# A change to a kernel

A Trainium2 kernel in raw Bass. Each change is traced through the code before it is run; then its result is given, and at the end why.

## The inputs

From the reference program:

~~~python
D_MODEL = 1024
BATCH = 1
SEQ = 512
DEPTH = 2
GRID_W = 64
CTX_LEN = 256
HEAD_DIM = 64
ROPE_THETA = 10000.0
Q_BLOCK = 128
EPS = 1e-6
GLA_HEADS = 4
GLA_DK = 32
GLA_DV = 64
GLA_WIDTH = GLA_HEADS * GLA_DV
GLA_GATE_RANK = 16
GLA_GATE_NORM = 16.0
GLA_CHUNK = 64
MLA_HEADS = 6
MLA_NOPE = 64
MLA_ROPE = 32
MLA_V = 64
MLA_Q_LORA = 256
MLA_KV_LORA = 256
MLA_WIDTH = MLA_HEADS * MLA_V
GQA_HEADS = 6
GQA_KV_HEADS = 2
GQA_GROUP = GQA_HEADS // GQA_KV_HEADS
GQA_WIDTH = GQA_HEADS * HEAD_DIM
D_MIX = GLA_WIDTH + MLA_WIDTH + GQA_WIDTH
GLA_COLS = (GLA_HEADS * GLA_DK, GLA_HEADS * GLA_DK, GLA_WIDTH, GLA_WIDTH, 2 * GLA_GATE_RANK)
MLA_COLS = (MLA_Q_LORA, MLA_KV_LORA, MLA_ROPE, MLA_WIDTH)
GQA_COLS = (GQA_HEADS * HEAD_DIM, GQA_KV_HEADS * HEAD_DIM, GQA_KV_HEADS * HEAD_DIM, GQA_WIDTH)
IN_COLS = GLA_COLS + MLA_COLS + GQA_COLS
D_IN = sum(IN_COLS)
kernel_name = 'hybrid_gla_mla_gqa_diffusion_trunk'
_drawn_inputs = setup_inputs
def setup_inputs(seed: int = 0) -> dict:
    key = jax.random.key(seed)
    ks = jax.random.split(key, 24)
    f32 = jnp.float32
    L = DEPTH
    def nrm(k, shape, s):
        return jax.random.normal(k, shape, f32) * s
    def gain(k, shape):
        return 1.0 + 0.02 * jax.random.normal(k, shape, f32)
    return {
        'x': nrm(ks[0], (BATCH, SEQ, D_MODEL), 1.0),
        'c': nrm(ks[1], (BATCH, D_MODEL), 1.0),
        'ctx': nrm(ks[2], (BATCH, CTX_LEN, D_MODEL), 1.0),
        'c_ctx': nrm(ks[3], (D_MODEL,), 1.0),
        'norm_w': gain(ks[4], (L, D_MODEL)),
        'w_mod': nrm(ks[5], (L, D_MODEL, 3 * D_MODEL), D_MODEL ** -0.5),
        'b_mod': nrm(ks[6], (L, 3 * D_MODEL), 0.01),
        'w_in': nrm(ks[7], (L, D_MODEL, D_IN), D_MODEL ** -0.5),
        'gla_w_a_fwd': nrm(ks[8], (L, GLA_GATE_RANK, GLA_HEADS * GLA_DK), GLA_GATE_RANK ** -0.5),
        'gla_b_a_fwd': nrm(ks[9], (L, GLA_HEADS * GLA_DK), 0.1),
        'gla_w_a_bwd': nrm(ks[10], (L, GLA_GATE_RANK, GLA_HEADS * GLA_DK), GLA_GATE_RANK ** -0.5),
        'gla_b_a_bwd': nrm(ks[11], (L, GLA_HEADS * GLA_DK), 0.1),
        'gla_norm_w': gain(ks[12], (L, GLA_DV)),
        'mla_q_norm_w': gain(ks[13], (L, MLA_Q_LORA)),
        'mla_w_uq': nrm(ks[14], (L, MLA_Q_LORA, MLA_HEADS * (MLA_NOPE + MLA_ROPE)), MLA_Q_LORA ** -0.5),
        'mla_kv_norm_w': gain(ks[15], (L, MLA_KV_LORA)),
        'mla_w_ukv': nrm(ks[16], (L, MLA_KV_LORA, MLA_HEADS * (MLA_NOPE + MLA_V)), MLA_KV_LORA ** -0.5),
        'gqa_q_norm_w': gain(ks[17], (L, HEAD_DIM)),
        'gqa_k_norm_w': gain(ks[18], (L, HEAD_DIM)),
        'w_out': nrm(ks[19], (L, D_MIX, D_MODEL), D_MIX ** -0.5),
        'final_norm_w': gain(ks[20], (D_MODEL,)),
    }
def setup_inputs(seed=0):
    import zlib
    import numpy as np
    out = dict(_drawn_inputs(seed))
    spreads = {}
    factors = {'norm_w': 4.242,
     'b_mod': 3.903,
     'gla_b_a_fwd': 3.726,
     'gla_b_a_bwd': 4.498,
     'gla_norm_w': 8.0,
     'mla_q_norm_w': 8.0,
     'mla_kv_norm_w': 8.0,
     'gqa_q_norm_w': 8.0,
     'gqa_k_norm_w': 8.0,
     'final_norm_w': 2.947}
    for name, (base, spread) in spreads.items():
        noise = np.random.default_rng([zlib.crc32(name.encode()), seed]).standard_normal(out[name].shape)
        drawn = base * np.exp(spread * noise) if base else spread * noise
        out[name] = jnp.asarray(drawn.astype(out[name].dtype))
    for name, factor in factors.items():
        out[name] = (out[name] * factor).astype(out[name].dtype)
    return out
~~~

## The kernel

This version passes the check below. Parts that the changes do not touch are left out, as marked.

~~~python
from contextlib import ExitStack
import numpy as np
import concourse.bass as bass
from concourse import mybir
ALU = mybir.AluOpType
ACT = mybir.ActivationFunctionType
F32 = mybir.dt.float32
F32R = mybir.dt.float32r
BF16 = mybir.dt.bfloat16
I32 = mybir.dt.int32
AX = mybir.AxisListType.X
P = 128
DEPTH = 2
D = 1024
KD = D // P
NC_TOK, NL_TOK = 256, 512
T = NC_TOK + NL_TOK
TILES = T // P
CTX, LAT = (0, NC_TOK), (NC_TOK, NL_TOK)
EPS = 1e-6
GLA_H, GLA_DK, GLA_DV, CHUNK, RANK = 4, 32, 64, 64, 16
NCHUNK = T // CHUNK
MLA_H, NOPE, ROPE, LORA = 6, 64, 32, 256
GQA_H, HD = 6, 64
MLA_SCALE = (NOPE + ROPE) ** -0.5
GQA_SCALE = HD ** -0.5
GLA_Q, GLA_K, GLA_V, GLA_Z, GLA_A = 0, 128, 256, 512, 768
MLA_CQ, MLA_CKV, MLA_KR, MLA_Z = 800, 1056, 1312, 1344
GQA_Q, GQA_K, GQA_V, GQA_Z = 1728, 2112, 2240, 2368
V_C, V_CC, V_NORM, V_BMOD, V_MQ, V_MKV, V_GBF, V_GBB, V_GN, V_QN, V_KN, V_ROWS = \
# ... lines 31 to 37 stand in the diff
       "z5", "ds1", "z6", "z7"]
UNITS = [("small", 0, ((0, GLA_A, 32), (32, GLA_A, 32), (64, MLA_KR, 32)))] + \
    [(name, slot, ((0, col, P),)) for name, slot, col in (
        ("cq0", 1, MLA_CQ), ("cq1", 2, MLA_CQ + P), ("ckv0", 3, MLA_CKV), ("ckv1", 0, MLA_CKV + P),
        ("gq0", 1, GQA_Q), ("gq1", 2, GQA_Q + P), ("gq2", 3, GQA_Q + 2 * P), ("gk", 1, GQA_K),
        ("glaq", 2, GLA_Q), ("glak", 3, GLA_K), ("tok", 0, GLA_V), ("tok", 1, GLA_V + P), ("tok", 2, GQA_V),
# ... lines 44 to 49 stand in the diff
    query = name[0] == "z" or name in ("cq0", "cq1", "gq0", "gq1", "gq2", "glaq", "q")
    return [LAT] if layer == DEPTH - 1 and query else [CTX, LAT]
def norm_chunk(item, name, layer):
    c = CTX if item[-1] == "c" else LAT
    return [c] if c in chunks_of(name, layer) else []
def gss_order(layer):
    return [(int(item[3]), c) for item in SEQ if item[:3] == "gss"
            for c in norm_chunk(item, ("gq0", "gq1", "gq2", "gk")[int(item[3])], layer)]
def out_tiles(layer):
    return list(range(2, TILES)) if layer == DEPTH - 1 else list(range(TILES))
def mod_of_head(l, h):
    if 1 <= h <= 4 and l + 1 < DEPTH:
        return "mod", l + 1, h - 1
    if h in (7, 8):
        return "mod", l, h - 3
# ... lines 65 to 71 stand in the diff
def unit_read(l, u):
# ... lines 73 to 86 stand in the diff
        self.before = before
        self.sems, self.count, self.mark = {}, {}, {}
        self.order, self.freed = [], {}
        self.pv_order, self.pv_freed = [], {}
    def sem(self, stage):
        if stage not in self.sems:
            self.sems[stage] = self.ctx.enter_context(self.nc.semaphore(stage))
            self.count[stage] = 0
        return self.sems[stage]
    def up(self, stage, *step, by=1):
        s = self.sem(stage)
        self.count[stage] += by
        self.mark[(stage, step)] = self.count[stage]
        return s, by
    def dma(self, stage, *step):
        return self.up(stage, *step, by=16)
    def at(self, stage, *step):
        return self.sem(stage), self.before.mark[(stage, step)] if self.before else 1
    def let_go(self, group, stage, *step):
        self.freed.setdefault(group, []).append((stage, step))
    def bank(self, group):
        return self.before.order.index(group) % RING if self.before else 0
def build(nc, tally, a, out):
    up, dma, at, let_go = tally.up, tally.dma, tally.at, tally.let_go
    with ExitStack() as ctx:
        tally.ctx, tally.nc = ctx, nc
        def sb(name, shape, dt=F32):
            return ctx.enter_context(nc.sbuf_tensor(name, shape, dt))
# ... lines 115 to 119 left out
        pv_banks = [ctx.enter_context(nc.psum_tensor(f"pv{i}", [P, 512], F32)) for i in range(2)]
        def ps(*group):
            return banks[tally.bank(group)]
        hA, y_hi = twice("hA", [P, KD * T])
        hT = hA[:].rearrange("p (k t) -> p k t", k=KD)
# ... lines 125 to 133 left out
        W, w_lo = twice("W", [P, 2, KD, 512])
        XA = sb("XA", [P, TILES * D])
        X = XA[:].rearrange("p (t n) -> p t n", t=TILES)
# ... lines 137 to 144 left out
        xn = YA[:].rearrange("p (t n) -> p t n", t=TILES)
        Y = YA[:].rearrange("p (k t) -> p k t", k=KD)
        glaqk, glaqk_parts = twice("glaqk", [P, 2, T])
        small = sb("small", [P, T])
        cqkv = sb("cqkv", [P, 4, T])
        CQ = cqkv[:].rearrange("p f t -> p (f t)")
        gate = CQ[:, 0:2048].rearrange("p (s n) -> p s n", s=2)
        fnw = CQ[:, 2048:3072]
        gqk, gqk_parts = twice("gqk", [P, 4, T])
        glav, glav_parts = twice("glav", [P, TILES, 256])
# ... lines 155 to 160 stand in the diff
        tz = sb("tz", [P, 2, 512])
        rt = sb("rt", [P, 2, 512])
        cumA = sb("cumA", [P, 2 * T])
        cum = [cumA[:, d * T:(d + 1) * T] for d in range(2)]
        brow = cumA[:, 0:1024].rearrange("p (b n) -> p b n", b=2)
        modrow = cumA[:, 1024:1536]
        w_units = W[:].rearrange("p a k n -> p (a k n)").rearrange("p (b s k n) -> p b s k n", b=2, s=4, k=KD)
        w_unit_parts = w_lo[:].rearrange("p a k n -> p (a k n)").rearrange("p (b s k n) -> p b s k n", b=2, s=4, k=KD)
        h_f32 = XA[:].rearrange("p (k t) -> p k t", k=KD)
# ... lines 170 to 173 left out
        ident, blk, perm = con[:, C_ID:C_ID + P], con[:, C_BLK:C_BLK + P], con[:, C_PERM:C_PERM + P]
# ... lines 175 to 182 left out
        vt = sb("vt", [P, V_ROWS])
        vth = sb("vth", [P, V_ROWS])
        ct = sb("ct", [P, 2, 16])
        sc = sb("sc", [P, KD, 32])
        modc = sb("modc", [P, 16, 2])
        mA = sb("mA", [P, KD, 2])
        mB = sb("mB", [P, KD, 2])
        ssx = sb("ssx", [P, TILES])
        rx = sb("rx", [P, TILES])
        dec = sb("dec", [P, 2, NCHUNK])
        on = sq[:, 0, :].rearrange("p (b c) -> p b c", b=2)
# ... lines 194 to 202 left out
        h_hi = y_hi
        h_lo = [h_low[:, k, :] for k in range(5)] + [rounded[:, k, :] for k in range(2)] + [y_lo[:, KD - 1, :]]
# ... lines 205 to 212 left out
        def chunk_order(d):
            nctx = NC_TOK // CHUNK
            if d == 0:
                return list(range(NCHUNK))
            return list(range(nctx - 1, -1, -1)) + list(range(NCHUNK - 1, nctx - 1, -1))
        def lat_of(l):
            return slice(NC_TOK, T) if l == DEPTH - 1 else slice(0, T)
        def pv_index(l, h, q0):
            if l == 0:
                return 2 * h + (q0 > 0)
# ... lines 223 to 228 stand in the diff
            if u == per - 1:
                return "pv_filled", l, h, 256
            if l < DEPTH - 1 and u == 1:
                return "pv_filled", l, h, 0
            return "prob_used", l, slot
        block = ctx.enter_context(nc.Block())
        @block.sync
        def _(sp):
            def block_dma(i):
                kind, l, b = W_SEQ[i]
                if i >= 2:
                    sp.wait_ge(*at("filled", "block", i - 2))
                if i in AFTER_IN:
                    sp.wait_ge(*at("filled", "F", AFTER_IN[i], "z7", LAT))
# ... lines 243 to 255 stand in the diff
                    sp.dma_start(w_units[:, 0, slot, :, o:o + n], src[:, :, c:c + n])\
# ... lines 257 to 263 stand in the diff
            rows(V_BMOD, 48, a["b_mod"].rearrange("l (k p) -> (l k) p", p=P))
            rows(V_MQ, 4, a["mla_q_norm_w"].rearrange("l (k p) -> (l k) p", p=P))
            rows(V_MKV, 4, a["mla_kv_norm_w"].rearrange("l (k p) -> (l k) p", p=P))
            rows(V_GBF, 2, a["gla_b_a_fwd"])
            rows(V_GBB, 2, a["gla_b_a_bwd"])
            for r, name in ((V_GN, "gla_norm_w"), (V_QN, "gqa_q_norm_w"), (V_KN, "gqa_k_norm_w")):
                for half in range(2):
                    sp.dma_start(vec[r:r + 2, half * 64:half * 64 + 64], a[name]).then_inc(*dma("vec_in"))
# ... lines 272 to 283 stand in the diff
        @block.gpsimd
        def _(pool):
            pool.memset(ones[:], 1.0).then_inc(*up("pool_init"))
            pool.memset(eps[:], EPS).then_inc(*up("pool_init"))
            pool.memset(sc[:], 0.0).then_inc(*up("pool_init", "sc"))
# ... lines 289 to 293 left out
            def round_k(l, h):
                pool.wait_ge(*at("k_in", l, h, LAT))
# ... lines 296 to 301 left out
            def layer_weights(l):
                pool.wait_ge(*at("pool_init", "wa"))
                if l:
                    pool.wait_ge(*at("filled", "ga", l - 1, 1, LAT))
                    pool.wait_ge(*at("filled", "sc", l - 1, heads[-1], 256, TILES - 1))
                pool.dma_start(wa[0:RANK, 0, :], a["gla_w_a_fwd"][l]).then_inc(*dma("wa_in", l))
                pool.dma_start(wa[RANK:2 * RANK, 1, :], a["gla_w_a_bwd"][l]).then_inc(*dma("wa_in", l))
                for f in range(2):
                    pool.dma_start(wuq[:, f, :, 0:96], a["mla_w_uq"][l, f * P:(f + 1) * P, :].rearrange(
                        "p (h c) -> p h c", h=MLA_H)).then_inc(*dma("wu_in", l))
# ... lines 312 to 314 left out
            for l in range(DEPTH):
# ... lines 316 to 378 left out
                if l == 0:
                    for t in range(TILES):
                        src = a["ctx"][0, t * P:(t + 1) * P, :] if t < 2 else a["x"][0, (t - 2) * P:(t - 1) * P, :]
                        pool.dma_start(X[:, t, :], src).then_inc(*dma("x_back", l))
                else:
                    pool.wait_ge(*at("x_saved", l - 1))
                    for t in range(2, TILES):
                        pool.dma_start(X[:, t, :], x_dram[(t - 2) * P:(t - 1) * P, :]).then_inc(*dma("x_back", l))
                if l == DEPTH - 1:
                    pool.dma_start(fnw, a["final_norm_w"].partition_broadcast(P)).then_inc(*dma("fnw_in"))
                if l < DEPTH - 1:
                    layer_weights(l + 1)
                    for t in range(2, TILES):
                        pool.wait_ge(*at("resid", l, t, 1))
                        pool.dma_start(x_dram[(t - 2) * P:(t - 1) * P, :], X[:, t, :]).then_inc(*dma("x_saved", l))
            for t in range(2, TILES):
                pool.wait_ge(*at("final", t))
                pool.dma_start(out[0, (t - 2) * P:(t - 1) * P, :], X[:, t, :]).then_inc(*dma("stored"))
            pool.wait_ge(*at("stored"))
        @block.scalar
        def _(act):
            act.wait_ge(*at("vec_turned"))
            act.activation(ct[:, 0, :], vt[:, 0:16], ACT.Tanh, scale=0.5).then_inc(*up("cond_tanh"))
            act.preload_act_table_set("natural_log_exp_and_others")
            def mod_rows(l, b):
                if b < 4:
# ... lines 405 to 411 stand in the diff
                        act.wait_ge(*at("filled", "gate", l, b - 4, s))
                        act.activation(gate[:, s, 512 * (b - 4):512 * (b - 3)], ps("gate", l, b - 4, s)[:],
                                       ACT.Copy).then_inc(*up("gate_row", l, b - 4, s))
                        let_go(("gate", l, b - 4, s), "gate_row", l, b - 4, s)
            def rms(stage, group, n, scale, *key):
                act.wait_ge(*at("filled", *group))
                act.activation(rs[:, 0:n], ps(*group)[:, 0:n], ACT.Ln, bias=eps[:, 0:1], scale=scale)\
                    .then_inc(*up(stage + "_ln", *key))
                let_go(group, stage + "_ln", *key)
                act.wait_ge(*at(stage + "_ln", *key))
# ... lines 422 to 433 stand in the diff
                    act.wait_ge(*at("x_sq", l, t))
                    act.activation(rx[:, t:t + 1], ssx[:, t:t + 1], ACT.Ln, bias=eps[:, 0:1],
                                   scale=1.0 / D).then_inc(*up("x_ln", l, t))
                    act.wait_ge(*at("x_ln", l, t))
                    act.activation(rx[:, t:t + 1], rx[:, t:t + 1], ACT.Exp, scale=-0.5)\
# ... lines 439 to 471 stand in the diff
                        unit_high(u)
                    if item in ("small", "glaq", "glak"):
                        for c in chunks_of(item, l):
                            act.wait_ge(*at("filled", "F", l, item, c))
                            dst = small[:] if item == "small" else glaqk[:, item == "glak", :]
                            act.activation(dst[:, c[0]:sum(c)], ps("F", l, item, c)[:, 0:c[1]], ACT.Copy)\
                                .then_inc(*up("act_proj", l, item, c))
                            let_go(("F", l, item, c), "act_proj", l, item, c)
                    elif item[0] == "z":
                        for c in chunks_of(item, l):
                            act.wait_ge(*at("filled", "F", l, item, c))
                            if zi >= 2:
                                act.wait_ge(*at("zgate", l, zi - 2))
                            act.activation(tz[:, zi % 2, 0:c[1]], ps("F", l, item, c)[:, 0:c[1]], ACT.Tanh,
                                           scale=0.5).then_inc(*up("ztanh", l, zi))
                            zi += 1
                    elif item[:3] == "tok":
                        for t in [int(item[3])]:
                            act.wait_ge(*at("filled", "tok", l, t))
                            act.activation(glav[:, t, :], ps("tok", l, t)[:, 0:256], ACT.Copy)\
                                .then_inc(*up("glav", l, t))
                    elif item == "ga":
                        for d in range(2):
                            col = (V_GBF, V_GBB)[d] + l
                            for c in (CTX, LAT):
                                act.wait_ge(*at("filled", "ga", l, d, c))
                                act.activation(kd[d][:, c[0]:sum(c)], ps("ga", l, d, c)[:, 0:c[1]], ACT.Abs,
                                               bias=vt[:, col:col + 1]).then_inc(*up("g_abs", l, d, c))
# ... lines 500 to 661 left out
                        act.activation(prob[slot % 4][:, 0:nq], ps("sc", l, h, q0, kt)[:, 0:nq], ACT.Exp,
                                       scale=MLA_SCALE if h < MLA_H else GQA_SCALE)\
# ... lines 664 to 699 left out
        def _(dve):
            dve.wait_ge(*at("filled", "vec"))
            dve.tensor_copy(vt[:], ps("vec")[:, 0:V_ROWS]).then_inc(*up("vec_turned"))
            let_go(("vec",), "vec_turned")
            dve.wait_ge(*at("vec_turned"))
            dve.tensor_scalar(vth[:], vt[:], 0.5, None, ALU.mult).then_inc(*up("vec_half"))
# ... lines 706 to 708 left out
            dve.scalar_tensor_tensor(out=sc[:, :, 0:2].rearrange("p k s -> p s k"),
                                     in0=ct[:, 0, :].rearrange("p (s k) -> p s k", s=2), scalar=1.0,
                                     in1=vth[:, 0:16].rearrange("p (s k) -> p s k", s=2),
                                     op0=ALU.add, op1=ALU.mult).then_inc(*up("cond_silu"))
# ... lines 713 to 757 stand in the diff
                    dve.tensor_tensor(h_lo[k], h_f32[:, k, :], h_hi[:, k, :].bitcast(F32), ALU.subtract)\
                        .then_inc(*up("h_split", l, k))
                def unit_low(u):
                    slot = UNITS[u][1]
# ... lines 762 to 769 stand in the diff
                        unit_low(u)
                    if item == "small":
                        dve.wait_ge(*at("act_proj", l, "small", LAT))
                        dve.wait_ge(*at("con_in"))
                        lat = slice(256, T)
                        dve.tensor_tensor(rt[64:96, 0, :], small[96:128, lat], tabm[96:128, :], ALU.mult)\
# ... lines 776 to 781 left out
                    elif item in ("cq0", "cq1", "ckv0", "ckv1", "gq0", "gq1", "gq2", "gk"):
                        i = ("cq0", "cq1", "ckv0", "ckv1", "gq0", "gq1", "gq2", "gk").index(item)
                        for c in chunks_of(item, l):
                            dve.wait_ge(*at("filled", "F", l, item, c))
                            dst = cqkv[:, i, :] if i < 4 else gqk[:, i - 4, :]
                            dve.tensor_copy(dst[:, c[0]:sum(c)], ps("F", l, item, c)[:, 0:c[1]])\
                                .then_inc(*up("dve_proj", l, item, c))
                            let_go(("F", l, item, c), "dve_proj", l, item, c)
                    elif item[0] == "z":
                        for c in chunks_of(item, l):
                            dve.wait_ge(*at("ztanh", l, zi))
                            dve.scalar_tensor_tensor(out=Y[:, int(item[1]), c[0]:sum(c)],
                                                     in0=tz[:, zi % 2, 0:c[1]], scalar=1.0,
                                                     in1=ps("F", l, item, c)[:, 0:c[1]], op0=ALU.add,
                                                     op1=ALU.mult).then_inc(*up("zgate", l, zi))
                            let_go(("F", l, item, c), "zgate", l, zi)
                            zi += 1
                    elif item[:3] == "tok":
                        for t in [int(item[3])]:
                            dve.wait_ge(*at("glav", l, t))
                            src = ps("tok", l, t)[:, 256:384].rearrange("p (g v) -> p g v", g=2)
# ... lines 803 to 811 left out
                                dve.tensor_scalar(qd[d][:, c[0]:sum(c)], ps("ga", l, d, c)[:, 0:c[1]],
                                                  vt[:, col:col + 1], 0.0, ALU.add, ALU.min)\
# ... lines 814 to 1017 left out
                    dve.tensor_tensor(modrow, ps("mod", l, b)[:], brow[:, b - 4, :], ALU.add)\
# ... lines 1019 to 1068 left out
                for n in range(2):
                    for t in out_tiles(l):
# ... lines 1071 to 1081 left out
                        dve.tensor_tensor(xs, xs, rt[:, i % 2, :], ALU.add).then_inc(*up("resid", l, t, n))
# ... lines 1083 to 1087 left out
        def _(pe):
            def open_(*group):
                tally.order.append(group)
                i = len(tally.order) - 1
                if tally.before and i >= RING:
                    for stage, step in tally.before.freed[tally.before.order[i - RING]]:
                        pe.wait_ge(*at(stage, *step))
                return banks[i % RING]
            def close(mm, *group):
                mm.then_inc(*up("filled", *group))
                mm_group[0] = group
            mm_group = [None]
            def block_done(i):
                tally.mark[("filled", ("block", i))] = tally.count["filled"]
            def block_wait(i):
                pe.wait_ge(*at(f"w_half{i % 2}", i))
            pe.wait_ge(*at("vec_in"))
            pe.wait_ge(*at("ident_in"))
# ... lines 1106 to 1124 stand in the diff
                    close(mm, "modT", l, b)
                else:
                    for s in range(2):
# ... lines 1128 to 1139 stand in the diff
                            pe.wait_ge(*at("xhat", l, t))
                            mm = pe.transpose(p[:, P * j:P * j + P], xn[:, t, P * k:P * k + P], ident)
                        close(mm, "xT", l, k, part)
                for item in SEQ:
                    if item[:3] == "tok":
                        for t in [int(item[3])]:
                            p = open_("tok", l, t)
                            if t == 0:
                                pe.wait_ge(*at("w_split", l, UNIT_OF["tok"] + 2))
                            high, low = (w_unit_parts[:, b, 0:3] for b in (1, 0))
                            tok = slice(t * P, (t + 1) * P)
                            o = p[:, 0:384].rearrange("p (s n) -> p s n", s=3)
                            for k in range(KD):
                                pe.matmul(o, h_hi[:, k, tok], high[:, :, k, :], start=(k == 0), stop=False)
                                pe.matmul(o, h_hi[:, k, tok], low[:, :, k, :], start=False, stop=False)
# ... lines 1155 to 1173 stand in the diff
                        for d in range(2):
                            for c in (CTX, LAT):
                                p = open_("ga", l, d, c)
                                close(pe.matmul(p[:, 0:c[1]], wa[:, d, :], small[0:32, c[0]:sum(c)], start=True,
                                                stop=True), "ga", l, d, c)
                    elif item[:2] == "ss":
                        j = int(item[2])
                        for c in norm_chunk(item, "q" if j == 0 else "kv", l):
                            p = open_("ss", l, j, c)
                            pe.wait_ge(*at("lora_sq", l, j, c))
                            for f in range(2):
                                mm = pe.matmul(p[:, 0:c[1]], ones[:], sq[:, f, 0:c[1]], start=(f == 0), stop=(f == 1))
                            close(mm, "ss", l, j, c)
                    elif item[:3] == "gss":
                        i = int(item[3])
                        for c in norm_chunk(item, ("gq0", "gq1", "gq2", "gk")[i], l):
                            p = open_("gss", l, i, c)
                            pe.wait_ge(*at("gqa_sq", l, i, c))
                            half = gss_order(l).index((i, c)) % 2
                            close(pe.matmul(p[:, 0:c[1]], blk, sq[:, half, 0:c[1]], start=True, stop=True),
                                  "gss", l, i, c)
                    elif item[:4] == "rope":
                        i = int(item[4])
                        p = open_("rope", l, i)
                        pe.wait_ge(*at("gqa_norm", l, i, LAT))
                        close(pe.matmul(p[:], perm, gqk[:, i, 256:T], start=True, stop=True), "rope", l, i)
                    elif item == "kdT":
                        for d in range(2):
                            pe.wait_ge(*at("gla_kd", l, d))
                            for half in range(2):
                                p = open_("kdT", l, d, half)
                                for j in range(3):
                                    t = 3 * half + j
                                    mm = pe.transpose(p[:, P * j:P * j + P], kd[d][:, t * P:t * P + P], ident)
                                close(mm, "kdT", l, d, half)
                    elif item[:2] == "ds":
                        pe.wait_ge(*at("glav", l, TILES - 1))
                        for d in [int(item[2])]:
                            pe.wait_ge(*at("kdtok", l, d, 1))
                            for par in range(2):
                                p = open_("ds", l, d, par)
                                r = slice(64 * par, 64 * par + 64)
                                for j in range(TILES):
                                    for h in range(GLA_H):
                                        mm = pe.matmul(p[32 * h:32 * h + 32, 64 * j:64 * j + 64],
# ... lines 1219 to 1460 left out
~~~

## The check

Each version is built for the chip and then run in the instruction-level simulator with its race detector on. The run must end, and the outputs must be finite and agree with the reference within bounds. A version can fail by a data race, a semaphore race, a deadlock, NaN or inf, wrong values, a read of memory that it has not written, or a refusal by the build. The simulator fills memory that was never written with NaN and refuses most reads of bytes that still belong to an earlier tile.

## Change 1, to the kernel above

~~~diff
--- before.py
+++ after.py
@@ -31,7 +31,7 @@
     0, 8, 16, 32, 80, 84, 88, 90, 92, 94, 96, 98
 C_ID, C_BLK, C_PERM, C_SEL, C_MF, C_MB, C_COSG, C_SING, C_TABM, C_BD, C_END = \
     0, 128, 256, 384, 640, 768, 896, 1408, 1920, 2432, 2436
-SEQ = ["small", "cq0", "ga", "cq1", "ga2", "ckv0", "ss0c", "ckv1", "ss0l", "gq0", "ss1c", "gq1", "ss1l",
+SEQ = ["small", "cq0", "cq1", "ga", "ckv0", "ga2", "ss0c", "ckv1", "ss0l", "gq0", "ss1c", "gq1", "ss1l",
        "gsq0c", "gq2", "gss0c", "gsq0l", "gk", "gss0l", "gsq1c", "glaq", "gss1c", "gsq1l", "glak", "glamul",
        "gss1l", "gsq2c", "tok0", "gss2c", "gsq2l", "tok1", "gss2l", "gsq3c", "tok2", "gss3c", "gsq3l", "tok3",
        "gss3l", "tok4", "kdT", "rope0", "tok5", "rope1", "z0", "rope2", "rope3", "z1", "z2", "z3", "ds0", "z4",
@@ -44,6 +44,7 @@
         ("z0", 3, GLA_Z), ("z1", 0, GLA_Z + P), ("z2", 1, MLA_Z), ("z3", 2, MLA_Z + P), ("z4", 3, MLA_Z + 2 * P),
         ("z5", 0, GQA_Z), ("z6", 1, GQA_Z + P), ("z7", 2, GQA_Z + 2 * P))]
 UNIT_OF = {name: u for u, (name, _, _) in reversed(list(enumerate(UNITS)))}
+FIRST = ("small", "cq0", "cq1")
 RING = 6
 MAX_FROM = (3, 2)
 def chunks_of(name, layer):
@@ -65,7 +66,7 @@
     return None
 def units_split_at(item):
     u = UNIT_OF.get("tok" if item == "tok0" else item)
-    return {None: [], UNIT_OF["glak"]: [12, 13], UNIT_OF["tok"]: [14], UNIT_OF["z0"]: [15, 16]}.get(
+    return {None: [], 0: [], UNIT_OF["glak"]: [12, 13], UNIT_OF["tok"]: [14], UNIT_OF["z0"]: [15, 16]}.get(
         u, [u + 2] if u is not None and u + 2 < len(UNITS) else [])
 def slot_before(u):
     return max((v for v in range(u) if UNITS[v][1] == UNITS[u][1]), default=None)
@@ -73,14 +74,14 @@
     name = UNITS[u][0]
     return ("filled", "tok", l, TILES - 1) if name == "tok" else ("filled", "F", l, name, LAT)
 def w_blocks():
-    seq = [("mod", 0, b) for b in range(4)]
+    seq = []
     for l in range(DEPTH):
         seq += [mod_of_head(l, h) for h in range(12) if mod_of_head(l, h)]
         seq += [("out", l, b) for b in range(2)]
     return seq
 W_SEQ = w_blocks()
 W_POS = {b: i for i, b in enumerate(W_SEQ)}
-IN_AFTER = [W_POS[("mod", 0, 2)]] + [W_POS[("out", l, 0)] for l in range(DEPTH - 1)]
+IN_AFTER = [-2] + [W_POS[("out", l, 0)] for l in range(DEPTH - 1)]
 AFTER_IN = {IN_AFTER[l] + 2 + j: l for l in range(DEPTH) for j in range(2)}
 class Tally:
     def __init__(self, before=None):
@@ -155,6 +156,14 @@
         vg = sb("vg", [P, TILES, 2, 192])
         wuq, wuq_parts = twice("wuq", [P, 2, MLA_H, 128])
         wukv, wukv_parts = twice("wukv", [P, 2, MLA_H, 128])
+        early = [[(gqk[:].rearrange("p f t -> p (f t)"), glaqk[:].rearrange("p f t -> p (f t)")),
+                  (cqkv[:].rearrange("p f t -> p (f t)"), glav[:].rearrange("p t c -> p (t c)"))][i] for i in range(2)]
+        early = [[(e[:, 512 * k:512 * k + 512] if k < 6 else f[:, 512 * (k - 6):512 * (k - 5)]) for k in range(KD)]
+                 for e, f in early]
+        early_parts = [(gqk[:].rearrange("p f t -> p (f t)").rearrange("p (k n) -> p k n", k=6),
+                        glaqk[:].rearrange("p f t -> p (f t)").rearrange("p (k n) -> p k n", k=3)[:, 0:2]),
+                       (cqkv[:].rearrange("p f t -> p (f t)").rearrange("p (k n) -> p k n", k=6),
+                        glav[:].rearrange("p t c -> p (t c)").rearrange("p (k n) -> p k n", k=3)[:, 0:2])]
         wa = sb("wa", [32, 2, P])
         sq, sq_parts = twice("sq", [P, 2, 512])
         rs = sb("rs", [P, 512])
@@ -223,6 +232,10 @@
             return 24 + h
         def pv_owner(i):
             return (0, i // 2, (0, 256)[i % 2]) if i < 24 else (1, i - 24, 256)
+        def mod_bank(l, b):
+            return pv_banks[0] if l == 0 and b < 4 else ps("mod", l, b)
+        def turned_bank(l, b):
+            return pv_banks[1] if l == 0 else ps("modT", l, b)
         def prob_reader(l, slot):
             per = sum(nk // P for _, _, nk in qbs(l))
             h, u = divmod(slot, per)
@@ -243,13 +256,27 @@
                 dst = W[:, i % 2]
                 stage = f"w_half{i % 2}"
                 src = a["w_mod" if kind == "mod" else "w_out"][l].rearrange("(k p) n -> p k n", p=P)
-                sp.dma_start(dst, src[:, :, 512 * b:512 * b + 512]).then_inc(*dma(stage, i))
+                if kind == "mod" and b < 4:
+                    for half in range(2):
+                        sp.dma_start(dst[:, :, 256 * half:256 * half + 256],
+                                     src[:, :, D * half + 256 * b:D * half + 256 * b + 256]).then_inc(*dma(stage, i))
+                else:
+                    sp.dma_start(dst, src[:, :, 512 * b:512 * b + 512]).then_inc(*dma(stage, i))
+            def early_mod_dma(b):
+                src = a["w_mod"][0].rearrange("(k p) n -> p k n", p=P)
+                if b >= 2:
+                    sp.wait_ge(*at("filled", "mod", 0, b - 2))
+                for half in range(2):
+                    c = slice(D * half + 256 * b, D * half + 256 * b + 256)
+                    for part, ks in zip(early_parts[b % 2], (slice(0, 6), slice(6, KD))):
+                        sp.dma_start(part[:, :, 256 * half:256 * half + 256], src[:, ks, c])\
+                            .then_inc(*dma(f"w_early{b % 2}", b))
             def unit_dma(l, u):
                 name, slot, cols = UNITS[u]
                 before = slot_before(u)
-                if before is None:
+                if before is None and l:
                     sp.wait_ge(*at("filled", "block", IN_AFTER[l]))
-                else:
+                elif before is not None:
                     sp.wait_ge(*at(*unit_read(l, before)))
                 src = a["w_in"][l].rearrange("(k p) n -> p k n", p=P)
                 for o, c, n in cols:
@@ -257,7 +284,6 @@
                         .then_inc(*dma(f"w_unit{slot}", l, u))
             def rows(r, n, src):
                 sp.dma_start(vec[r:r + n, :], src).then_inc(*dma("vec_in"))
-            block_dma(0)
             rows(V_C, 8, a["c"][0, :].rearrange("(k p) -> k p", p=P))
             rows(V_CC, 8, a["c_ctx"].rearrange("(k p) -> k p", p=P))
             rows(V_NORM, 16, a["norm_w"].rearrange("l (k p) -> (l k) p", p=P))
@@ -272,12 +298,17 @@
             sp.dma_start(con[:, C_ID:C_ID + P], a["consts"][:, C_ID:C_ID + P]).then_inc(*dma("ident_in"))
             for t in range(TILES):
                 src = a["ctx"][0, t * P:(t + 1) * P, :] if t < 2 else a["x"][0, (t - 2) * P:(t - 1) * P, :]
-                sp.dma_start(X[:, t, :], src).then_inc(*dma("x_in", 0))
-            for i in range(1, 4):
-                block_dma(i)
+                sp.dma_start(X[:, t, :], src).then_inc(*dma(f"x_in", 0, t))
+            unit_dma(0, 0)
+            early_mod_dma(0)
+            unit_dma(0, 1)
+            unit_dma(0, 2)
+            for b in range(1, 4):
+                early_mod_dma(b)
+            unit_dma(0, 3)
             sp.dma_start(con[:, P:C_END], a["consts"][:, P:C_END]).then_inc(*dma("con_in"))
             for l in range(DEPTH):
-                for u in range(len(UNITS)):
+                for u in range(0 if l else 4, len(UNITS)):
                     unit_dma(l, u)
                 for i in range(IN_AFTER[l] + 2, IN_AFTER[l + 1] + 2 if l + 1 < DEPTH else len(W_SEQ)):
                     block_dma(i)
@@ -405,7 +436,7 @@
                     act.wait_ge(*at("filled", "mod", l, b))
                     if (l, b) != (0, 0):
                         act.wait_ge(*at("filled", "modT", *((l, b - 1) if b else (l - 1, 3))))
-                    act.activation(modrow, ps("mod", l, b)[:], ACT.Copy).then_inc(*up("modrow", l, b))
+                    act.activation(modrow, mod_bank(l, b)[:], ACT.Copy).then_inc(*up("modrow", l, b))
                     let_go(("mod", l, b), "modrow", l, b)
                 else:
                     for s in range(2):
@@ -422,12 +453,13 @@
                 act.activation(rs[:, 0:n], rs[:, 0:n], ACT.Exp, scale=-0.5).then_inc(*up(stage + "_rstd", *key))
             def x_rstd(l, tiles):
                 if l == 0:
-                    act.wait_ge(*at("x_in", 0))
                     act.wait_ge(*at("pool_init", "end"))
                 for t in tiles:
+                    if l == 0:
+                        act.wait_ge(*at("x_in", 0, t))
                     if l:
                         act.wait_ge(*at("resid", l - 1, t, 1))
-                    if t > tiles[0]:
+                    if t > (0 if l == 0 else tiles[0]):
                         act.wait_ge(*at("x_sq", l, t - 1))
                     act.activation(tz[:].rearrange("p a b -> p (a b)"), X[:, t, :], ACT.Square,
                                    accum_out=ssx[:, t:t + 1]).then_inc(*up("x_sq", l, t))
@@ -439,33 +471,54 @@
                         .then_inc(*up("x_rstd", l, t))
             prev_norm = None
             for l in range(DEPTH):
-                if l == 0:
-                    mod_rows(0, 0)
-                x_rstd(l, list(range(TILES)))
-                if l == 0:
-                    for b in range(1, 4):
-                        mod_rows(0, b)
-                act.wait_ge(*at("mod_cols", l))
+                if l:
+                    x_rstd(l, list(range(TILES)))
                 def unit_high(u):
                     slot = UNITS[u][1]
                     act.wait_ge(*at(f"w_unit{slot}", l, u))
                     if u == 0:
                         act.wait_ge(*at("swap_kr", l))
-                    if slot_before(u) is None:
+                    if slot_before(u) is None and l:
                         act.wait_ge(*at("filled", "block", IN_AFTER[l] + 1))
                     act.activation(w_unit_parts[:, 1, slot], w_units[:, 0, slot], ACT.Copy).then_inc(*up("w_high", l, u))
-                act.wait_ge(*at("xhat", l, TILES - 1))
-                if l:
+                def modulate(k):
+                    for part, c in ((0, CTX), (1, LAT)):
+                        act.wait_ge(*at("mod_cols", l, k // 2 if l == 0 else 3))
+                        if l:
+                            act.wait_ge(*at("filled", "xT", l, k, part))
+                        src = ps("xT", l, k, part)[:, 0:c[1]] if l else hT[:, k, c[0]:sum(c)]
+                        act.activation(h_f32[:, k, c[0]:sum(c)], src, ACT.Identity, bias=mB[:, k, 1 - part:2 - part],
+                                       scale=mA[:, k, 1 - part:2 - part]).then_inc(*up("h_f32", l, k, part))
+                        let_go(("xT", l, k, part), "h_f32", l, k, part)
+                def turned_copy(t):
+                    act.wait_ge(*at("filled", "xr", t, 0))
+                    act.activation(hT[:, 0:4, t * P:t * P + P], ps("xr", t, 0)[:].rearrange("p (k t) -> p k t", k=4),
+                                   ACT.Copy).then_inc(*up("xr_act", t))
+                    let_go(("xr", t, 0), "xr_act", t)
+                if l == 0:
+                    for t in range(TILES):
+                        x_rstd(0, [t])
+                        if t:
+                            turned_copy(t - 1)
+                    turned_copy(TILES - 1)
+                    unit_high(0)
+                    mod_rows(0, 0)
+                    unit_high(1)
+                    unit_high(2)
+                    act.wait_ge(*at("xr_act", TILES - 1))
+                    act.wait_ge(*at("xr_dve", TILES - 1))
+                    for b in range(4):
+                        if b:
+                            mod_rows(0, b)
+                        modulate(2 * b)
+                        modulate(2 * b + 1)
+                else:
+                    act.wait_ge(*at("xhat", l, TILES - 1))
                     act.wait_ge(*at("x_saved", l - 1))
-                for k in range(KD):
-                    for part, c in ((0, CTX), (1, LAT)):
-                        act.wait_ge(*at("filled", "xT", l, k, part))
-                        act.activation(h_f32[:, k, c[0]:sum(c)], ps("xT", l, k, part)[:, 0:c[1]], ACT.Identity,
-                                       bias=mB[:, k, 1 - part:2 - part], scale=mA[:, k, 1 - part:2 - part])\
-                            .then_inc(*up("h_f32", l, k, part))
-                        let_go(("xT", l, k, part), "h_f32", l, k, part)
-                for u in range(2):
-                    unit_high(u)
+                    for k in range(KD):
+                        modulate(k)
+                    for u in range(3):
+                        unit_high(u)
                 zi = 0
                 for item in SEQ:
                     for u in units_split_at(item):
@@ -713,45 +766,47 @@
             def mod_cols(l, b):
                 dve.wait_ge(*at("filled", "modT", l, b))
                 if b == 0 and l:
-                    dve.wait_ge(*at("mod_cols", l - 1))
-                src = ps("modT", l, b)[:].rearrange("p (f j r) -> p f r j", f=4, j=4)[:, :, 0:2, :]
+                    dve.wait_ge(*at("mod_cols", l - 1, 3))
+                    dve.wait_ge(*at("h_f32", l - 1, KD - 1, 1))
+                src = turned_bank(l, b)[:].rearrange("p (f j r) -> p f r j", f=4, j=4)[:, :, 0:2, :]
                 dve.tensor_reduce(modc[:, 4 * b:4 * b + 4, :], src, AX, ALU.add).then_inc(*up("mod_sum", l, b))
                 let_go(("modT", l, b), "mod_sum", l, b)
-                if b == 3:
-                    bm = V_BMOD + 24 * l
-                    if l:
-                        dve.wait_ge(*at("h_f32", l - 1, KD - 1, 1))
-                    dve.wait_ge(*at("mod_sum", l, 3))
-                    dve.tensor_tensor(mB[:], modc[:, 0:8, :], vt[:, bm:bm + 8].unsqueeze(2).broadcast_to([P, 8, 2]),
-                                      ALU.add).then_inc(*up("mod_b", l))
-                    dve.tensor_tensor(mA[:], modc[:, 8:16, :],
-                                      vt[:, bm + 8:bm + 16].unsqueeze(2).broadcast_to([P, 8, 2]),
-                                      ALU.add).then_inc(*up("mod_a", l))
-                    dve.wait_ge(*at("mod_a", l))
-                    nw = V_NORM + 8 * l
-                    dve.scalar_tensor_tensor(out=mA[:], in0=mA[:], scalar=1.0,
-                                             in1=vt[:, nw:nw + 8].unsqueeze(2).broadcast_to([P, 8, 2]),
-                                             op0=ALU.add, op1=ALU.mult).then_inc(*up("mod_cols", l))
-            def xhat(l):
-                for t in range(TILES):
-                    dve.wait_ge(*at("x_rstd", l, t))
-                    if l and t == 0:
-                        dve.wait_ge(*at("filled", "out", l - 1, out_tiles(l - 1)[-1], 1))
-                    dve.tensor_scalar(xn[:, t, :], X[:, t, :], rx[:, t:t + 1], None, ALU.mult)\
-                        .then_inc(*up("xhat", l, t))
+                bm, ks = V_BMOD + 24 * l + 2 * b, slice(2 * b, 2 * b + 2)
+                dve.wait_ge(*at("mod_sum", l, b))
+                dve.tensor_tensor(mB[:, ks, :], modc[:, 4 * b:4 * b + 2, :],
+                                  vt[:, bm:bm + 2].unsqueeze(2).broadcast_to([P, 2, 2]), ALU.add)\
+                    .then_inc(*up("mod_b", l, b))
+                dve.tensor_tensor(mA[:, ks, :], modc[:, 4 * b + 2:4 * b + 4, :],
+                                  vt[:, bm + 8:bm + 10].unsqueeze(2).broadcast_to([P, 2, 2]), ALU.add)\
+                    .then_inc(*up("mod_a", l, b))
+                dve.wait_ge(*at("mod_a", l, b))
+                nw = V_NORM + 8 * l + 2 * b
+                dve.scalar_tensor_tensor(out=mA[:, ks, :], in0=mA[:, ks, :], scalar=1.0,
+                                         in1=vt[:, nw:nw + 2].unsqueeze(2).broadcast_to([P, 2, 2]),
+                                         op0=ALU.add, op1=ALU.mult).then_inc(*up("mod_cols", l, b))
+            def xhat(l, t):
+                dve.wait_ge(*at("x_rstd", l, t))
+                if l and t == 0:
+                    dve.wait_ge(*at("filled", "out", l - 1, out_tiles(l - 1)[-1], 1))
+                dve.tensor_scalar(xn[:, t, :], X[:, t, :], rx[:, t:t + 1], None, ALU.mult)\
+                    .then_inc(*up("xhat", l, t))
+            def turned_copy(t):
+                dve.wait_ge(*at("filled", "xr", t, 1))
+                dve.tensor_copy(hT[:, 4:KD, t * P:t * P + P], ps("xr", t, 1)[:].rearrange("p (k t) -> p k t", k=4))\
+                    .then_inc(*up("xr_dve", t))
+                let_go(("xr", t, 1), "xr_dve", t)
             def final(t):
                 dve.wait_ge(*at("x_rstd", DEPTH, t))
                 dve.wait_ge(*at("fnw_in"))
                 dve.scalar_tensor_tensor(out=X[:, t, :], in0=X[:, t, :], scalar=rx[:, t:t + 1], in1=fnw,
                                          op0=ALU.mult, op1=ALU.mult).then_inc(*up("final", t))
-            mod_cols(0, 0)
-            xhat(0)
-            for b in range(1, 4):
-                mod_cols(0, b)
+            for t in range(TILES):
+                xhat(0, t)
+                if t:
+                    turned_copy(t - 1)
+            turned_copy(TILES - 1)
             for l in range(DEPTH):
-                if l:
-                    xhat(l)
-                for k in range(KD):
+                def split_hidden(k):
                     dve.wait_ge(*at("h_f32", l, k, 1))
                     dve.tensor_copy(h_hi[:, k, :], h_f32[:, k, :]).then_inc(*up("h_high", l, k))
                     dve.wait_ge(*at("h_high", l, k))
@@ -762,8 +817,23 @@
                     dve.wait_ge(*at("w_high", l, u))
                     dve.tensor_tensor(w_unit_parts[:, 0, slot], w_units[:, 0, slot],
                                       w_unit_parts[:, 1, slot].bitcast(F32), ALU.subtract).then_inc(*up("w_split", l, u))
-                for u in range(2):
-                    unit_low(u)
+                if l == 0:
+                    unit_low(0)
+                    mod_cols(0, 0)
+                    unit_low(1)
+                    unit_low(2)
+                    for b in range(4):
+                        if b:
+                            mod_cols(0, b)
+                        split_hidden(2 * b)
+                        split_hidden(2 * b + 1)
+                else:
+                    for t in range(TILES):
+                        xhat(l, t)
+                    for k in range(KD):
+                        split_hidden(k)
+                    for u in range(3):
+                        unit_low(u)
                 zi = 0
                 for item in SEQ:
                     for u in units_split_at(item):
@@ -1106,19 +1176,31 @@
             p = open_("vec")
             close(pe.transpose(p[:, 0:V_ROWS], vec, ident[0:V_ROWS, 0:V_ROWS]), "vec")
             def mod(l, b):
-                i = W_POS[("mod", l, b)]
-                p = open_("mod", l, b)
-                block_wait(i)
+                if l == 0 and b < 4:
+                    p, w = mod_bank(l, b), early[b % 2]
+                    if b:
+                        pe.wait_ge(*at("modrow", l, b - 1))
+                    pe.wait_ge(*at(f"w_early{b % 2}", b))
+                else:
+                    i = W_POS[("mod", l, b)]
+                    p, w = open_("mod", l, b), [W[:, i % 2, k, :] for k in range(KD)]
+                    block_wait(i)
                 for r in range(2):
                     for j in range(4):
                         k = 4 * r + j
-                        mm = pe.matmul(p[32 * j:32 * j + 32, :], sc[:, k, :], W[:, i % 2, k, :], start=(r == 0),
+                        mm = pe.matmul(p[32 * j:32 * j + 32, :], sc[:, k, :], w[k], start=(r == 0),
                                        stop=(r == 1), skip_group_check=True)
                 close(mm, "mod", l, b)
-                block_done(i)
+                if l or b >= 4:
+                    block_done(i)
             def mod_turn(l, b):
                 if b < 4:
-                    q = open_("modT", l, b)
+                    if l:
+                        q = open_("modT", l, b)
+                    else:
+                        q = turned_bank(l, b)
+                        if b:
+                            pe.wait_ge(*at("mod_sum", l, b - 1))
                     pe.wait_ge(*at("modrow", l, b))
                     for f in range(4):
                         mm = pe.transpose(q[:, P * f:P * f + P], modrow[:, P * f:P * f + P], ident)
@@ -1128,12 +1210,41 @@
                         q = open_("gate", l, b - 4, s)
                         pe.wait_ge(*at("modrow_gate", l, b - 4))
                         close(pe.matmul(q[:], sel[:, s, :], modrow, start=True, stop=True), "gate", l, b - 4, s)
+            for t in range(TILES):
+                pe.wait_ge(*at("xhat", 0, t))
+                for half in range(2):
+                    p = open_("xr", t, half)
+                    for j in range(4):
+                        k = 4 * half + j
+                        mm = pe.transpose(p[:, P * j:P * j + P], xn[:, t, P * k:P * k + P], ident)
+                    close(mm, "xr", t, half)
+            def unit_products(p, l, item, c, ks):
+                slot = UNITS[UNIT_OF[item]][1]
+                pe.wait_ge(*at("w_split", l, UNIT_OF[item]))
+                high, low = (w_unit_parts[:, b, slot] for b in (1, 0))
+                toks = slice(c[0], sum(c))
+                for k in ks:
+                    pe.wait_ge(*at("h_split", l, k))
+                    pe.matmul(p[:, 0:c[1]], high[:, k, :], h_hi[:, k, toks], start=(k == 0), stop=False)
+                    pe.matmul(p[:, 0:c[1]], low[:, k, :], h_hi[:, k, toks], start=False, stop=False)
+                    mm = pe.matmul(p[:, 0:c[1]], high[:, k, :], h_lo[k][:, toks], start=False, stop=(k == KD - 1))
+                return mm
             pe.wait_ge(*at("cond_silu"))
+            mod(0, 0)
+            mod_turn(0, 0)
+            ahead = []
             for b in range(4):
-                mod(0, b)
-                mod_turn(0, b)
+                if b < 3:
+                    mod(0, b + 1)
+                    mod_turn(0, b + 1)
+                if b == 0:
+                    ahead = [(item, c, open_("F", 0, item, c)) for item in FIRST for c in chunks_of(item, 0)]
+                for item, c, p in ahead:
+                    mm = unit_products(p, 0, item, c, (2 * b, 2 * b + 1))
+                    if b == 3:
+                        close(mm, "F", 0, item, c)
             for l in range(DEPTH):
-                for k in range(KD):
+                for k in range(KD) if l else ():
                     for part, tiles in ((0, (0, 1)), (1, (2, 3, 4, 5))):
                         p = open_("xT", l, k, part)
                         for j, t in enumerate(tiles):
@@ -1155,19 +1266,9 @@
                                 mm = pe.matmul(o, h_lo[k][:, tok], high[:, :, k, :], start=False, stop=(k == KD - 1))
                             close(mm, "tok", l, t)
                     elif item in UNIT_OF:
-                        slot = UNITS[UNIT_OF[item]][1]
-                        pe.wait_ge(*at("w_split", l, UNIT_OF[item]))
-                        high, low = (w_unit_parts[:, b, slot] for b in (1, 0))
-                        for c in chunks_of(item, l):
+                        for c in () if l == 0 and item in FIRST else chunks_of(item, l):
                             p = open_("F", l, item, c)
-                            for k in range(KD):
-                                pe.wait_ge(*at("h_split", l, k))
-                                toks = slice(c[0], sum(c))
-                                pe.matmul(p[:, 0:c[1]], high[:, k, :], h_hi[:, k, toks], start=(k == 0), stop=False)
-                                pe.matmul(p[:, 0:c[1]], low[:, k, :], h_hi[:, k, toks], start=False, stop=False)
-                                mm = pe.matmul(p[:, 0:c[1]], high[:, k, :], h_lo[k][:, toks], start=False,
-                                               stop=(k == KD - 1))
-                            close(mm, "F", l, item, c)
+                            close(unit_products(p, l, item, c, range(KD)), "F", l, item, c)
                     elif item == "ga":
                         pe.wait_ge(*at("wa_in", l))
                         pe.wait_ge(*at("act_proj", l, "small", LAT))
~~~

### Trace

1. The hunks, in the diff's order.
 - `SEQ`: `cq1` moves ahead of `ga`, and `ckv0` ahead of `ga2`.
 - `FIRST` is new, and `units_split_at` returns `[]` for unit 0.
 - `w_blocks` loses its four layer-0 blocks, and `IN_AFTER[0]` becomes -2.
 - `early`/`early_parts` are views of `gqk`, `glaqk`, `cqkv` and `glav`.
 - `mod_bank`/`turned_bank` use `pv_banks` for layer 0.
 - SP: `early_mod_dma` on `w_early0/1`, split mod blocks, units 0 to 3 issued early, and `x_in` marked per tile.
 - ACT: per-tile `x_rstd`, `turned_copy`, `modulate`, three units split up front.
 - DVE: `mod_cols` per block, `turned_copy`, `split_hidden`.
 - PE: `xr` transposes, layer-0 `mod` from `early`, `unit_products` run ahead over six banks.

2. Block indices. For layer 0, `mod_of_head` gives mod(1,0..3), then mod(0,4) and mod(0,5), so `W_SEQ` indices 0..5, followed by out(0,0) and out(0,1) at 6 and 7. `IN_AFTER` is [-2, 6]. `AFTER_IN` maps 0 and 1 to layer 0, and 8 and 9 to layer 1. The SP loop runs blocks 0..7 and then 8..11. Blocks 0 and 1 wait for `at("filled", "F", 0, "z7", LAT)`, the last read of the units in `W`; blocks from 2 wait on block i-2. This closes.

3. Column layout. `D * half + 256 * b` puts shift columns in the first 256 and scale columns in the second. After the turn, f = 0,1 are shift blocks 2b, 2b+1 and f = 2,3 are scale. `mod_cols` reads `modc[:, 4b:4b+2]` for `mB` and `4b+2:4b+4` for `mA`, with biases at `bm` and `bm + 8`. For b = 3, `ks` is 6:8 and the bias rows are 6,7 and 14,15. `block_dma` splits layer 1 the same way, its two increments raise one stage to its final mark, and blocks 4 and 5 keep contiguous gate columns. This closes.

4. Early buffers. `gqk` and `cqkv` each hold 4*768 = 3072 = 6*512 floats; `glaqk` and `glav` each hold 1536 = 3*512, of which two rows are used. Block 0 has four DMAs, so `w_early0` is 64 and block 2 brings it to 128. Could block 2 fill block 0's wait? No: `sp.wait_ge(*at("filled", "mod", 0, b - 2))` stands first, and that matmul waited for 64. Could a projection overwrite weights? The printed `cqkv` writes follow `filled F`, closed at b = 3 after mod(0,3). Pool's omitted instructions cannot be checked.

5. The `x_in` change. SP issues six loads with no wait between them:
 `sp.dma_start(X[:, t, :], src).then_inc(*dma(f"x_in", 0, t))`.
 The f-string has no placeholder, so the stage is `x_in` for every t. `up` obtains `self.sem(stage)` by stage alone; the step enters only `mark`. The marks are therefore 16, 32, 48, 64, 80 and 96 on one semaphore. The old ACT wait, `at("x_in", 0)`, carried the last mark, 96, which only all six loads can meet. The new one, `act.wait_ge(*at("x_in", 0, t))`, asks for 16 at t = 0, 48 at t = 2 and 96 at t = 5.

6. Can another load meet the wait for 16? The Trainium skill's "DMA: Bandwidth & Descriptors" states that completion is not FIFO per issuing engine, that a DMA's 16 counts come from engines finishing separately, and that two in-flight DMAs sharing a semaphore can satisfy a wait before the earlier one has landed. For example, 12 counts from tile 0 and 4 from tile 1 reach 16. ACT then runs `ACT.Square` on `X[:, 0, :]` with part of tile 0 absent. No wait between the six loads closes this; only t = 5 is exact. The same premature release leaves a data race on `X`, but its cause is that different increments can meet the semaphore wait.

7. Is there another order for the tile read? `x_rstd` waits additionally on `pool_init` and, for t > 0, on `x_sq` of t-1; neither concerns the loads. DVE's `xhat` waits on `x_rstd`, which inherits the same hole. The suspicion stands.

8. Ring. `vec` is group 0, the twelve `xr` groups are 1..12, and the six run-ahead `F` groups are 13..18. Group 13 waits for what freed group 7, and group 18 for group 12: all `xr_act` or `xr_dve`. The next opens are `ga`, groups 19..22, needing `small` and `cq0` freed by `act_proj` and `dve_proj`; both follow closes already issued. No cycle appears there.

9. Layer-0 modulation order. PE's mod(0,1) waits `modrow` 0. ACT writes it, splits units 1 and 2, then waits `mod_cols` 0. DVE issues `mod_cols(0, 0)` before `unit_low(1)`, so ACT can proceed. mod_turn(0,1) needs `modrow` 1, which ACT reaches after k = 0,1. PE's products for k = 0,1 then follow. At b = 3 only products remain. These printed waits form no cycle; the omitted `swap_kr` producer cannot be traced.

10. Overwrites. `h_f32` is in `XA`, but ACT first waits `xr_act` and `xr_dve` for tile 5, so every `xn` has been formed. `h_hi[:, k, :]` overwrites the storage of `hT[:, k]`, after `at("h_f32", l, k, 1)`; part 0 was issued earlier on the strict-FIFO ACT queue and incremented the same semaphore earlier. The pv banks: mod(0,b) waits `modrow` b-1, and the turn waits `mod_sum` b-1; the last `mod_sum` precedes `mod_cols` 3, hence the products for k = 6,7 and any later pv use on PE. These close.

11. Weighing. Steps 2 to 4 and 8 to 10 show no other fault in the printed lines. The `x_in` fault is met near the start, at the first tile wait, and holds in the ordering whatever values a run happens to see. The forecast is a semaphore race on `x_in`, with the data race on `X` as its consequence.

Verdict before the run: it fails with a semaphore race (chance of passing: 9 in 100).

### Result

The version failed with a semaphore race.

~~~text
SemaphoreRace: Activation (I-530) waits for semaphore $102 x_in >= 16, which can be met by SP (I-67) (incremented it to 16) and also by SP (I-72) (incremented it to 96): on hardware the wait may pass after either.
~~~

## Trying a fix

Steps 5 and 6 found this fault: $102 is `x_in`; ACT's wait I-530 for 16 can be met by SP's I-67 or by I-72, which reached 96. Each tile's load needs its own semaphore, in the producer and the wait alike, which keeps the per-tile start.

~~~diff
--- before.py
+++ after.py
@@ -299,5 +299,5 @@
             for t in range(TILES):
                 src = a["ctx"][0, t * P:(t + 1) * P, :] if t < 2 else a["x"][0, (t - 2) * P:(t - 1) * P, :]
-                sp.dma_start(X[:, t, :], src).then_inc(*dma(f"x_in", 0, t))
+                sp.dma_start(X[:, t, :], src).then_inc(*dma(f"x_in{t}", 0, t))
             unit_dma(0, 0)
             early_mod_dma(0)
@@ -457,5 +457,5 @@
                 for t in tiles:
                     if l == 0:
-                        act.wait_ge(*at("x_in", 0, t))
+                        act.wait_ge(*at(f"x_in{t}", 0, t))
                     if l:
                         act.wait_ge(*at("resid", l - 1, t, 1))
~~~

Each of the six stages then carries one load and a mark of 16, so only that tile's load can meet its wait. Five further semaphores are drawn from the core's 256; the total in use rests on left-out lines but likely fits. The first fault stopped the check early, so a second one may show, most likely between left-out Pool instructions and the early weight buffers. The printed waits there close, which makes a pass likely. Chance of passing: 77 in 100.

The patched version passed the check.

The run confirms that with one semaphore per load the check finds no race on `x_in` and no second fault; the patched version was not run on a chip. The patch cures the fault, adds no order between the loads and gives up nothing but five more semaphores. The forecast's total rested on left-out lines; the build's pass shows that they fit. The printed code shows no other place to mend.

## Why change 1 failed

The deciding rule, on the Trainium skill's page "DMA: Bandwidth & Descriptors", is that DMAs in flight on one semaphore can meet a wait before the earlier one has landed. An uncounted increment is safe when ordered after the wait or after the counted increments; these loads were ordered after neither. Before the change, the wait for the final mark needed all six loads.

A run on a chip could go wrong: the page reports stale partitions measured on trn2 from this pattern, and ACT's `Square` could read part of `X[:, 0, :]` before it arrives.

The trace in hindsight. The forecast before the run of change 1 was right. Steps 5 and 6 decided it, and they hold.

Steps 4 and 9 left Pool's omitted instructions and the `swap_kr` producer untraced. The patched version keeps all the rest of the change, so the check finds no fault there; that settles those doubts for the check, not for a chip.

To carry over. When one wait on a group of DMAs is split into per-DMA waits, check that each DMA in flight has its own semaphore, or that every increment a wait does not count is ordered after that wait or after the increments that it counts. Here the step argument changed only the mark, and intermediate multiples of 16 on a semaphore that unordered loads share identify no particular load.
